# A change to a kernel

A Trainium2 kernel in Tile. Each change is traced through the code before it is run; then its result is given, and at the end why.

## The inputs

From the reference program:

~~~python
D_MODEL = 1024
BATCH = 1
SEQ = 1024
DEPTH = 1
CHUNK = 128
GM_GROUPS = 8
GM_WIDTH = 512
GM_GROUP_DIM = GM_WIDTH // GM_GROUPS
N_HEADS = 8
N_KV_HEADS = 2
HEAD_DIM = 64
Q_PER_KV = N_HEADS // N_KV_HEADS
Q_WIDTH = N_HEADS * HEAD_DIM
KV_WIDTH = N_KV_HEADS * HEAD_DIM
WINDOW = 128
BLOCK = 128
N_BRANCH = 2
D_FF = ((-(-8 * D_MODEL // 3) + 255) // 256) * 256
IN_WIDTH = 2 * GM_WIDTH + Q_WIDTH + 2 * KV_WIDTH + N_BRANCH * D_MODEL
N_MOD = 6
EPS = 1e-6
NEG_INF = -1e30
kernel_name = "hybrid_gmlp_swa_alibi_adaln_encoder"
_drawn_inputs = setup_inputs
def setup_inputs(seed: int = 0) -> dict:
    key = jax.random.key(seed)
    ks = jax.random.split(key, 20)
    f32 = jnp.float32
    def nrm(k, shape, scale):
        return jax.random.normal(k, shape, f32) * scale
    def gain(k, shape):
        return 1.0 + 0.02 * jax.random.normal(k, shape, f32)
    L, D = DEPTH, D_MODEL
    return {
        "x": nrm(ks[0], (BATCH, SEQ, D), 1.0),
        "c": nrm(ks[1], (BATCH, D), 1.0),
        "w_ada": nrm(ks[2], (L, D, N_MOD * D), 0.5 * D ** -0.5),
        "b_ada": nrm(ks[3], (L, N_MOD * D), 0.02),
        "norm1_g": gain(ks[4], (L, D)),
        "w_in": nrm(ks[5], (L, D, IN_WIDTH), D ** -0.5),
        "gm_v_g": gain(ks[6], (L, GM_WIDTH)),
        "gm_w_s": nrm(ks[7], (L, GM_GROUPS, CHUNK, CHUNK), CHUNK ** -0.5),
        "gm_b_s": gain(ks[8], (L, GM_GROUPS, CHUNK)),
        "q_norm_g": gain(ks[9], (L, HEAD_DIM)),
        "k_norm_g": gain(ks[10], (L, HEAD_DIM)),
        "attn_sink": nrm(ks[11], (L, N_HEADS), 0.5),
        "w_a": nrm(ks[12], (L, GM_WIDTH, D), GM_WIDTH ** -0.5),
        "w_b": nrm(ks[13], (L, Q_WIDTH, D), Q_WIDTH ** -0.5),
        "w_o": nrm(ks[14], (L, D, D), D ** -0.5),
        "norm2_g": gain(ks[15], (L, D)),
        "w_ffn_in": nrm(ks[16], (L, D, 2 * D_FF), D ** -0.5),
        "w_ffn_out": nrm(ks[17], (L, D_FF, D), D_FF ** -0.5),
    }
def setup_inputs(seed=0):
    import zlib
    import numpy as np
    out = dict(_drawn_inputs(seed))
    spreads = {}
    factors = {'b_ada': 2.792,
     'norm1_g': 8.0,
     'gm_v_g': 8.0,
     'gm_b_s': 8.0,
     'q_norm_g': 8.0,
     'k_norm_g': 8.0,
     'attn_sink': 8.0,
     'norm2_g': 8.0}
    for name, (base, spread) in spreads.items():
        noise = np.random.default_rng([zlib.crc32(name.encode()), seed]).standard_normal(out[name].shape)
        drawn = base * np.exp(spread * noise) if base else spread * noise
        out[name] = __import__('jax').numpy.asarray(drawn.astype(out[name].dtype))
    for name, factor in factors.items():
        out[name] = (out[name] * factor).astype(out[name].dtype)
    return out
~~~

## The kernel

This version passes the check below. Parts that the changes do not touch are left out, as marked.

~~~python
from contextlib import ExitStack
import concourse.bass as bass
import concourse.tile as tile
from concourse import mybir
from concourse.masks import make_identity
from concourse._compat import with_exitstack
F32 = mybir.dt.float32
F32R = mybir.dt.float32r
BF16 = mybir.dt.bfloat16
AF = mybir.ActivationFunctionType
ALU = mybir.AluOpType
AX = mybir.AxisListType
PSUM = bass.MemoryType.PSUM
P = 128
D = 1024
S = 1024
KT = D // P
HALF = 512
NT = HALF // P
NB = S // P
GW = 512
GROUPS = 8
HD = 64
NH = 8
NKV = 2
QPK = NH // NKV
DFF = 2816
NF = DFF // P
EPS = 1e-6
NEG = -1e30
UNIT = 1024
FA, FB, FC = 2, 1, 4
# ... lines 33 to 39 stand in the diff
    WAIT = {"V": 0.08, "A": 0.08, "T": 0.4, "G": 0.1, "load": 3.5, "pair": 4.8, "row": 4.6, "none": 0.0, "store": 4.0}
    def __init__(self):
        self.ops, self.last, self.users = [], {}, {}
    def add(self, eng, cost, fn, reads=(), writes=()):
        n = len(self.ops)
        deps = set()
        for r in reads:
            if r in self.last:
                deps.add(self.last[r])
        for w in writes:
            deps.update(self.users.get(w, ()))
            if w in self.last:
                deps.add(self.last[w])
        for r in reads:
            self.users.setdefault(r, []).append(n)
        for w in writes:
            self.last[w], self.users[w] = n, []
        self.ops.append((eng, self.COST[cost], fn, deps, self.WAIT.get(cost, self.WAIT.get(eng))))
    def order(self, free):
        n = len(self.ops)
        late = [1e9] * n
        t = 0.0
        for i, (eng, cost, *_) in enumerate(self.ops):
            if eng == "T":
# ... lines 64 to 71 left out
        while len(start) < n:
            best = None
            for e, q in queues.items():
                for i in q[:1] if e in "TD" else q:
                    deps = self.ops[i][3]
                    if all(j in done for j in deps):
                        at = max([now[e]] + [done[j] for j in deps])
                        key = (max(at, now[e] + 0.3), late[i], i)
                        if best is None or key < best[0]:
                            best = (key, e, i, at)
            _, e, i, at = best
            queues[e].remove(i)
            start[i] = at
            now[e] = at + self.ops[i][1]
            done[i] = now[e] + self.ops[i][4]
        return sorted(range(n), key=lambda i: (start[i], i))
    def run(self, free):
        for i in self.order(free):
            if self.ops[i][2] is not None:
                self.ops[i][2]()
@with_exitstack
def kernel_body(
    ctx: ExitStack,
# ... lines 95 to 100 stand in the diff
    w_ada2: bass.AP,
    w_u: bass.AP,
    w_v: bass.AP,
    w_q: bass.AP,
    w_kv: bass.AP,
    w_ga: bass.AP,
    w_gb: bass.AP,
    w_s: bass.AP,
    w_ab: bass.AP,
    w_o: bass.AP,
    w_gate: bass.AP,
    w_up: bass.AP,
    w_out: bass.AP,
    outT: bass.AP,
):
    nc = tc.nc
    in_order = [False]
    class Engine:
        def __init__(self, eng):
            self.eng = eng
        def __getattr__(self, name):
            f = getattr(self.eng, name)
            def call(*args, **kw):
# ... lines 124 to 128 left out
    V, A, G, T = (Engine(e) for e in (nc.vector, nc.scalar, nc.gpsimd, nc.tensor))
# ... lines 130 to 136 left out
    dram = ctx.enter_context(tc.tile_pool(name="dram", bufs=1, space=bass.MemoryType.DRAM))
    psum = ctx.enter_context(pool("psum", 4, space=PSUM))
# ... lines 139 to 143 left out
        return psum.tile([P, 512], F32, tag="mm", name=nm("mm"))
    def at_bank():
        return psum.tile([P, 512], F32, tag="at", name=nm("at"))
# ... lines 147 to 163 left out
    def load(dst, src):
        ins = nc.sync.dma_start(dst, src)
        if not manual[0]:
            tc.keep_in_program_order(ins)
# ... lines 168 to 178 left out
    def raw_unit(src, halves=False):
        r = wpool.tile([P, UNIT], F32, tag="raw", name=nm("raw"))
        if halves:
            load(r.rearrange("p (h c) -> p h c", h=2),
                 src.rearrange("(h a) (b c) -> (a b) h c", h=2, b=2))
        else:
            load(r, src)
# ... lines 186 to 191 left out
        (eng or V).tensor_tensor(l, r, h.bitcast(F32), op=ALU.subtract)
        return h, l
    def mm3(out, a, b, first, last):
        T.matmul(out, a[0], b[0], start=first, stop=False)
        T.matmul(out, a[0], b[1], start=False, stop=False)
        T.matmul(out, a[1], b[0], start=False, stop=last)
    ident = const.tile([P, P], F32, tag="ident", name="ident")
    make_identity(nc, ident)
    ones = const.tile([P, P], F32, tag="ones", name="ones")
    V.memset(ones, 1.0)
    zeros = const.tile([P, P], F32R, tag="zeros", name="zeros")
    V.tensor_scalar(zeros, ones, 0.0, None, op0=ALU.mult)
# ... lines 204 to 207 left out
    epsc = const.tile([P, 1], F32, tag="epsc", name="epsc")
    V.memset(epsc, EPS)
# ... lines 210 to 213 left out
    def load_cond():
        load(cc[:, :80], cols)
    def silu_rows():
        pcs = [at_bank() for _ in range(2)]
        for i in range(KT):
            T.transpose(pcs[i // 4][:, (i % 4) * P : (i % 4 + 1) * P],
# ... lines 220 to 232 left out
    def ada_dot(r, col, cast=None, then=None, dot=None):
        c1 = slice(col, col + 1)
        if dot is None:
            dot = acc_mod[:, c1]
            V.scalar_tensor_tensor(out=r, in0=r, scalar=1.0, in1=silu_c, op0=ALU.mult, op1=ALU.mult,
                                   accum_out=dot)
# ... lines 239 to 248 left out
        A.activation(mod[:, c1], dot, AF.Identity, bias=added[:, c1], scale=factor)
    def ada_pair(k):
        r = midt(F32, 2)
        if k > 3:
            load(r.rearrange("p a b -> p (a b)"), w_ada1[k])
        else:
            for i in range(2):
                load(r[:, i, :], blocks(w_ada1[k])[i])
        return r
    x1d = dram.tile([D, S], F32, tag="x1d", name="x1d")
    hd = dram.tile([2, D, HALF], F32, tag="hd", name="hd")
    cd = dram.tile([P, D], F32, tag="cd", name="cd")
    pd = dram.tile([2, KT, 2, P, HALF], F32, tag="pd", name="pd")
    md = dram.tile([2, PLAIN_GATES * P, HALF], F32, tag="md", name="md")
    NP = NF // 2
    wS = dram.tile([NP, P, 4 * HALF], F32, tag="wS", name="wS")
    tA = dram.tile([NP, P, 4 * HALF], F32, tag="tA", name="tA")
    tB = dram.tile([NP, P, 4 * HALF], F32, tag="tB", name="tB")
    sO = dram.tile([KT // 2, P, 4 * HALF], F32, tag="sO", name="sO")
    sF = dram.tile([READY, P, 4 * HALF], F32, tag="sF", name="sF")
    apool_ctx = ExitStack()
    apool = apool_ctx.enter_context(pool("apool"))
    attp = apool_ctx.enter_context(pool("attp", 6))
    silu_c = apool.tile([P, D], F32, tag="silu_c", name="silu_c")
    rows = apool.tile([P, GW + 2 * HD + NH], F32, tag="rows", name="rows")
    vgain, gq, gk = rows[:, :GW], rows[:, GW : GW + HD], rows[:, GW + HD : GW + 2 * HD]
    sinkb = rows[:, GW + 2 * HD :]
    gqk = apool.tile([P, HD], F32, tag="gqk", name="gqk")
    nsink = apool.tile([P, NH], F32, tag="nsink", name="nsink")
    bias = apool.tile([P, NH, 384], BF16, tag="bias", name="bias")
    def attention_constants():
        load(rows, rowv.partition_broadcast(P))
        tc.keep_in_program_order(V.scalar_tensor_tensor(
            out=gqk, in0=gq, scalar=HD ** -0.5, in1=gk, op0=ALU.mult, op1=ALU.mult))
        V.tensor_scalar(nsink, sinkb, -1.0, None, op0=ALU.mult)
    def bias_base():
        d0, d1 = tmp()[:, :384], tmp()[:, :384]
        G.iota(d0, pattern=[[1, 384]], base=-P, channel_multiplier=-1,
# ... lines 287 to 300 stand in the diff
    def keep_going(bank, one, zero, n):
        for _ in range(n):
            T.matmul(bank, zero, one.unsqueeze(1).to_broadcast([P, 4, P]), start=False, stop=False)
    def rstd(sums, n, r):
        ms = sm(5, "ms")
        V.tensor_scalar(ms[:, :n], sums, 1.0 / D, EPS, op0=ALU.mult, op1=ALU.add)
        G.tensor_tensor(r[:, :n], ms[:, :n], nhalf[:, :n], op=ALU.pow)
    def col_rstd(ss, n, r):
        pt = at_bank()
        for i in range(n):
            T.matmul(pt[:, i : i + 1], ss[:, i * P : (i + 1) * P], ones[:, 0:1], start=True, stop=True)
        rstd(pt[:, :n], n, r)
    def spread(r, n):
        bc = at_bank()
        for i in range(n):
            T.transpose(bc[:, i * P : (i + 1) * P], r[:, i : i + 1].to_broadcast([P, P]), ident)
        return bc[:, : n * P]
    def ss_tile():
        return small.tile([P, 640], F32, tag="ss", name=nm("ss"), bufs=1)
    rcol = [const.tile([P, 5], F32, tag=f"rcol{i}", name=f"rcol{i}") for i in range(4)]
    def sumsq(src, first, ss):
        if first:
            A.activation(ss, src, AF.Square)
        else:
            q = tmp()
            A.activation(q, src, AF.Square)
            V.tensor_tensor(ss, ss, q, op=ALU.add)
    def modulate(src, rb, k, sc, sh, hH, hL, dst):
        shift = mod[:, sh + k : sh + k + 1]
        V.scalar_tensor_tensor(out=dst, in0=src, scalar=mod[:, sc + k : sc + k + 1], in1=rb,
                               op0=ALU.mult, op1=ALU.mult)
        A.activation(hH, dst, AF.Identity, bias=shift)
        V.scalar_tensor_tensor(out=hL, in0=dst, scalar=shift, in1=hH.bitcast(F32),
                               op0=ALU.add, op1=ALU.subtract)
    def split(src, dh, dl, eng=None):
        A.copy(dh, src)
        (eng or V).tensor_tensor(dl, src, dh.bitcast(F32), op=ALU.subtract)
    def kv_norms(banks, n):
        ms = sm(10, "kms")
        i = 0
        for bk, w in banks:
            m = w // 256
            kk = tmp()[:, : 2 * P].rearrange("p (t c) -> p t c", c=P)
            A.activation(kk[:, :m, :], bk[:, :w].rearrange("p (t c) -> p t c", c=256)[:, :, :P],
                         AF.Square)
# ... lines 346 to 366 left out
    def k_transpose(i, kds):
        n = len(kds)
        pt = at_bank()
        for h in range(NKV):
            for a, kd in enumerate(kds):
                o = (h * n + a) * P
                T.transpose(pt[:, o : o + P], kd[:, h].rearrange("p a b -> p (a b)"), ident)
# ... lines 374 to 377 left out
    def q_norm(q):
        qq = tmp()
        A.activation(qq, q, AF.Square)
        ms = sm(NH, "qms")
        V.tensor_reduce(out=ms, in_=qq.rearrange("p (h d) -> p h d", d=HD), axis=AX.X, op=ALU.add)
        V.tensor_scalar(ms, ms, 1.0 / HD, EPS, op0=ALU.mult, op1=ALU.add)
        r = sm(NH, "qrs")
        G.tensor_tensor(r, ms, nhalf[:, :NH], op=ALU.pow)
        return r
    def q_mult(q, r):
        q3 = q.rearrange("p (h d) -> p h d", d=HD)
        V.tensor_tensor(q3, q3, r.unsqueeze(2).to_broadcast([P, NH, HD]), op=ALU.mult)
# ... lines 390 to 399 left out
    def q_transpose(qhls, qdst):
        for g, qhl in enumerate(qhls):
            pt = at_bank()
            for j in range(4):
                T.transpose(pt[:, j * P : (j + 1) * P].bitcast(F32R),
# ... lines 405 to 411 left out
    def scores(b, koff, kv, qs):
# ... lines 413 to 417 left out
        for j in range(QPK):
            h = kv * QPK + j
            ps = at_bank()
            T.matmul(ps[:, :n], qs[:, h, :], kbuf[:, 0, kv, kc], start=True, stop=False)
            T.matmul(ps[:, :n], qs[:, h, :], kbuf[:, 1, kv, kc], start=False, stop=True)
            lb = attp.tile([P, 384], F32, tag="lb", name=nm("lb"), bufs=8)[:, :n]
            V.tensor_tensor_reduce(
                out=lb, in0=ps[:, :n], in1=bias[:, h, c0 : c0 + n], op0=ALU.add,
                op1=ALU.min, scale=-1.0, scalar=nsink[:, h : h + 1], accum_out=nmx[:, j : j + 1],
# ... lines 427 to 429 left out
    def exps(lbs, nmx, es, kv):
        V.tensor_tensor(es, sinkb[:, kv * QPK : (kv + 1) * QPK], nmx, op=ALU.add)
        den = sm(QPK, "den")
        for j in range(QPK):
            act[0] = after(A.activation(lbs[j], lbs[j], AF.Exp, bias=nmx[:, j : j + 1], scale=-1.0,
                                        accum_out=den[:, j : j + 1]), act[0])
        act[0] = after(A.activation(es, es, AF.Exp), act[0])
        return den
    def normalise(lbs, es, den):
        V.tensor_tensor(den, den, es, op=ALU.add)
        V.reciprocal(den, den)
        for j in range(QPK):
            V.tensor_scalar(lbs[j], lbs[j], den[:, j : j + 1], None, op0=ALU.mult)
    def transposed(lbs):
        pts = []
        for c in range(0, lbs[0].shape[-1], P):
            pt = at_bank()
            for j in range(QPK):
                T.transpose(pt[:, j * P : (j + 1) * P], lbs[j][:, c : c + P], ident)
# ... lines 449 to 453 left out
    def values(b, koff, kv, pts, vts, i, oH, oL):
        lo = window(b, koff)[0]
        po = at_bank()
        for sb, pt in enumerate(pts):
            vt = vts[lo + sb]
            for e in range(2):
                T.matmul(po, vt[:, kv, :], pt[e], start=sb + e == 0,
# ... lines 461 to 476 left out
    def merged_sums(p):
        t = mid.tile([P, 2048], F32, tag="mid", name=nm("wo"))
        for i in range(2):
            load(t[:, i * UNIT : (i + 1) * UNIT], w_o[2 * p + i])
        a11, a12, a21, a22 = (t[:, i * HALF : (i + 1) * HALF] for i in range(4))
# ... lines 482 to 497 left out
    def ada_late(r, col, row):
        V.scalar_tensor_tensor(out=r, in0=r, scalar=1.0, in1=row, op0=ALU.mult, op1=ALU.mult,
                               accum_out=acc_mod[:, col : col + 1])
# ... lines 501 to 510 left out
    def ada_next(n, row=None):
        for i in range(n):
            col = ada_queue.pop(0)
            if row is None or i:
                r = raw_unit(w_ada2[col - GT1])
            else:
                r = fps[0].tile([P, UNIT], F32, tag="ru", name=nm("ru"))
                load(r, w_ada2[col - GT1])
            ada_late(r, col, silu_c if row is None else row)
    def ada_load():
        r = midt(F32, 2)
        for i in range(2):
            col = ada_queue.pop(0)
            load(r[:, i, :], w_ada2[col - GT1])
            ada_loaded.append((r[:, i, :], col))
    def halo_mod(xh, k):
        A.activation(xh[:, k, :], xh[:, k, :], AF.Identity, scale=mod[:, SC1 + k : SC1 + k + 1],
                     bias=mod[:, SH1 + k : SH1 + k + 1])
    def x_rows(hf, k):
        return xB[k * P : (k + 1) * P, :] if hf else xA[:, k * HALF : (k + 1) * HALF]
    def half(hf):
        base = hf * NT
        koff = 0 if hf == 0 else NT - 1
        if hf == 0:
            in_order[0] = True
# ... lines 536 to 542 stand in the diff
                     xA[:, k * HALF : (k + n) * HALF])
                if k == 2:
                    load_cond()
            hd_store = lambda q, f: f(
                hd[0, q * HALF : (q + 1) * HALF, :].rearrange("(a p) t -> p a t", p=P), xt2[q])
            r = ada_pair(0)
            wq0, wk0 = (wpool.tile([P, UNIT], F32, tag="raw", name=nm("raw")) for _ in range(2))
            r1 = midt(F32, 2)
            load(r1[:, 0, :], blocks(w_ada1[1])[0])
            wq_half, wk_half = (blocks(w[0]) for w in (w_q, w_kv))
            load(wq0[:, :512], wq_half[0])
            load(wk0[:, :512], wk_half[0])
            load(r1[:, 1, :], blocks(w_ada1[1])[1])
# ... lines 556 to 562 stand in the diff
            sqs = [midt(F32, 4) for _ in range(2)]
            sq = [sqs[k // 4][:, k % 4, :] for k in range(KT)]
            add = lambda i, j: V.tensor_tensor(sq[i], sq[i], sq[j], op=ALU.add)
            square = lambda k: A.activation(sq[k], xt[k], AF.Square)
            def square_dve(k):
                V.tensor_tensor(sq[k], xt[k], xt[k], op=ALU.mult)
            def column_sums(q, last=False):
                for i in range(NT):
                    T.matmul(total[:, i * P : (i + 1) * P], q[:, i * P : (i + 1) * P], ones,
                             start=False, stop=last and i == NT - 1)
            square(0)
            square(1)
            add(0, 1)
            square(2)
            A.activation(silu_col, ccol, AF.Silu)
            cond = silu_rows()
            column_sums(sq[0])
            square(3)
            ada_base(V)
            add(2, 3)
            column_sums(sq[2])
            square_dve(5)
            square(4)
            add(4, 5)
# ... lines 587 to 592 left out
            root = sm(5, "ms")
            A.activation(root[:, :NT], total.rearrange("p (a b) -> p a b", b=P)[:, :, 0], AF.Sqrt, scale=1.0 / D, bias=epsc)
            wq, wk = ([wpool.tile([P, UNIT], F32R, tag=x, name=nm(x)) for x in ("wh", "wl")]
                      for _ in range(2))
            ada_dot(r[:, 0, :], SC1)
            V.reciprocal(rcol[0][:, :NT], root[:, :NT])
# ... lines 599 to 604 left out
            for i in range(NT):
                T.transpose(rp[:, i * P : (i + 1) * P], rcol[0][:, i : i + 1].to_broadcast([P, P]), ident)
            tot4 = at_bank()
            dot1 = tot4[:, 2 * P : 3 * P]
            for i in range(KT):
                T.matmul(dot1, r1[:, 0, i * P : (i + 1) * P], silu_col[:, i : i + 1].to_broadcast([P, P]),
# ... lines 611 to 622 left out
        for k in range(KT):
            if hf == 0:
# ... lines 625 to 627 left out
                    r = ada_pair(k + 1) if k else r1
                V.scalar_tensor_tensor(
                    out=x, in0=x, scalar=mod[:, SC1 + k : SC1 + k + 1],
                    in1=rb if k else rp, op0=ALU.mult, op1=ALU.mult)
                A.activation(hH[k // 4][:, k % 4, :], x, AF.Identity, bias=sh)
                def low_part(w, w0, cs):
                    V.tensor_tensor(w[1][:, cs], w0[:, cs], w[0][:, cs].bitcast(F32), op=ALU.subtract)
                if k == 0:
                    first_cols, last_cols = slice(0, 512), slice(512, UNIT)
                    V.tensor_copy(wq[0][:, first_cols], wq0[:, first_cols])
                    low_part(wq, wq0, first_cols)
                    A.copy(wk[0][:, first_cols], wk0[:, first_cols])
                elif k == 1:
                    low_part(wk, wk0, first_cols)
                    low_part(wq, wq0, last_cols)
                elif k == 2:
                    low_part(wk, wk0, last_cols)
                if k:
                    for w, w0 in lows:
                        low_part(w, w0, slice(0, UNIT))
                lows = []
                if k == 0:
                    rb = ss_tile()[:, :HALF]
# ... lines 651 to 660 stand in the diff
                    for a in range(b.start, b.stop):
                        halo_mod(xh, a)
                    A.copy(hl4[:, b, :], xh[:, b, :])
                def halo_low(b):
                    V.tensor_tensor(hl4[:, b.start + KT : b.stop + KT, :], xh[:, b, :],
                                    hl4[:, b, :].bitcast(F32), op=ALU.subtract)
                def halo_products(b, wk):
                    for a in range(b.start, b.stop):
                        o = (a % 4) * 256
                        mm3(kps[NT], (hl4[:, a, :], hl4[:, KT + a, :]),
# ... lines 671 to 692 stand in the diff
                if k == 0:
                    A.copy(wq[0][:, last_cols], wq0[:, last_cols])
                elif k == 1:
# ... lines 696 to 705 stand in the diff
                        wk = w_next
                    else:
                        wq_next = w_next
                if k == KT - 2:
                    load(cd, silu_c)
                if k == KT - 1:
                    hd_store(0, load)
            elif k == 0:
                wq, wk = early.pop(0), early.pop(0)
            if hf == 1:
                if k in (0, 2, 4):
                    wq_raw = raw_unit(w_q[k // 2 + 1])
                if k == 2:
                    wk_raw = raw_unit(w_kv[1])
                if k == 4:
                    wk = unit(None, V, wk_raw)
                if k in (1, 3, 5):
                    wq_next = unit(None, V, wq_raw)
                for _ in range((0, 3, 3, 2, 2, 2, 2, 2)[k]):
                    ada_late(*ada_loaded.pop(0), silu_c)
                if k < 7:
                    ada_load()
            sts = [(hH[k // 4][:, k % 4, t * P : (t + 1) * P], hL[k // 4][:, k % 4, t * P : (t + 1) * P])
                   for t in range(NT)]
            ksts = sts if hf == 0 else sts[1:]
            oq, ok = (k % 2) * 512, (k % 4) * 256
            q_parts = [(qps[t], sts[t], wq, oq, 512, True, True) for t in range(NT)]
            k_parts = [(kps[t], ksts[t], wk, ok, 256, hf == 1, hf == 1 or t % 2)
                       for t in range(len(ksts))]
            for group in ((q_parts, k_parts) if hf == 1 and k == 4 else (q_parts + k_parts,)):
                if hf == 0:
                    if k == 4:
                        passes, late = [(e, q_parts) for e in range(3)], [(e, k_parts) for e in range(3)]
                    elif k == 0:
                        passes, late = [(0, group), (2, group), (1, q_parts)], [(1, k_parts)]
                    else:
                        passes, late = [(0, q_parts)] + late + [(0, k_parts), (1, group), (2, group)], []
                elif k == 0:
                    passes = [(e, part) for part in (q_parts[:3], q_parts[3:], k_parts) for e in (None, 2)]
# ... lines 745 to 764 stand in the diff
        if hf == 0:
            attention_constants()
            hd_store(1, ordered_store)
        vts = {}
        if hf == 1:
            G.tensor_copy(kbuf[:, :, :, 0 : 2 * P], kbuf[:, :, :, 3 * P : 5 * P].bitcast(F32))
            vts[0], vts[1] = halo_v[3], halo_v[4]
        qs = [midt(F32R, 16), midt(F32R, 16)]
        wvs = [unit(w_v[0], V)]
        in_order[0] = True
        qraw = midt(F32, 4)
# ... lines 776 to 787 stand in the diff
            for t in range(NT):
                cols = slice(t * P, (t + 1) * P)
                mm3(vps[t], (hH[k // 4][:, k % 4, cols], hL[k // 4][:, k % 4, cols]),
                     (wv[0][:, o : o + 512], wv[1][:, o : o + 512]), k == 0, k == KT - 1)
        srcs = [w_u[k] for k in range(4)] + [w_gb[0], w_ga[0], w_gb[1], w_ga[1], w_s]
        srcs += [w_ab[0], w_ab[1]]
        units = []
        ups = []
        gates0 = []
        due = [0]
        def prepare(eng=G):
            if srcs:
                units.append(unit(srcs.pop(0), eng))
        def begin_unit():
            r = raw_unit(srcs.pop(0))
            h, l = (wpool.tile([P, UNIT], F32R, tag=x, name=nm(x)) for x in ("wh", "wl"))
            A.copy(h, r)
            units.append((h, l))
            return lambda: V.tensor_tensor(l, r, h.bitcast(F32), op=ALU.subtract)
        def prepare_due():
            for _ in range(due[0]):
                prepare()
            due[0] = 0
        def gate_part(wg, pg, ks):
# ... lines 812 to 819 left out
        def u_filler(k, ts):
            wu = units[k // 2]
            if not ups:
                ups.extend(mm_bank() for _ in range(NT))
            o = (k % 2) * 512
            for t in ts:
                cols = slice(t * P, (t + 1) * P)
                mm3(ups[t], (hH[k // 4][:, k % 4, cols], hL[k // 4][:, k % 4, cols]),
                     (wu[0][:, o : o + 512], wu[1][:, o : o + 512]), k == 0, k == KT - 1)
            if k == KT - 1:
                for t in ts:
                    A.copy(ut[:, t, :], ups[t])
            if k % 2 and ts[-1] == NT - 1:
                due[0] += 1
        def gate_filler(i, ks):
            if ks[0] == 0:
                gates0.append(mm_bank())
            gate_part(units[4 + i], gates0[i], ks)
            if ks[-1] == KT - 1 and i < 2:
                due[0] += 1
        fillers = [(u_filler, k, (t, t + 1)) for k in range(KT) for t in (0, 2)]
        fillers += [(gate_filler, i, (k, k + 1)) for i in range(4) for k in range(0, KT, 2)]
        def fill(n):
            for _ in range(n):
                if fillers:
                    f = fillers.pop(0)
# ... lines 846 to 853 stand in the diff
        if hf == 0:
            halo_v.update(vts)
        v_product(1)
        wvs.append(unit(w_v[2], V))
        qr += [q_norm(qraw[:, t, :]) for t in range(2, NT)]
        kdt = mid.tile([P, 2048], F32, tag="mid", name=nm("kd")).rearrange(
            "p (t h a d) -> p t h a d", h=NKV, a=2, d=HD)
        scale_k = lambda ts: [k_scale(kraw[t], kr[:, 2 * t : 2 * t + 2], kdt[:, t]) for t in ts]
        turn_k = lambda t, n: k_transpose(t + 2 * hf, [kdt[:, i] for i in range(t, t + n)])
        scale_k((0, 1))
        v_product(2)
        q_mult(qraw[:, 0, :], qr[0])
        v_product(3)
        q0 = q_split(qraw[:, 0, :])
        turn_k(0, 2)
        scale_k(range(2, nkv))
        wvs.append(unit(w_v[3], V))
        q_mult(qraw[:, 1, :], qr[1])
        v_product(4)
        vH = midt(F32R, GROUPS)
        vL = midt(F32R, GROUPS)
        ut = midt(F32, NT)
        oH = midt(F32R, 4)
        oL = midt(F32R, 4)
# ... lines 878 to 884 left out
        for t in range(NT):
# ... lines 886 to 889 left out
            if t < NT - 1:
# ... lines 891 to 893 left out
                if t == NT - 2:
                    A.activation(sm(QPK, "es"), ones[:, :QPK], AF.Exp)
                    sc = q_step(0)
                v_product(5 + t)
# ... lines 898 to 913 left out
        for s in range(nw):
# ... lines 915 to 933 left out
            if s == nw - 1:
                for vg in vgs:
                    act[0] = after(A.activation(vg, vg, AF.Gelu_apprx_tanh), act[0])
                for t, vg in enumerate(vgs[:3]):
                    V.tensor_tensor_reduce(
                        out=stream("hs"), in0=vg, in1=vg, op0=ALU.mult, op1=ALU.add,
                        scale=1.0, scalar=0.0, accum_out=vr[:, t : t + 1])
# ... lines 941 to 943 left out
            if s == nw - 1:
                A.activation(stream("hs"), vgs[3], AF.Square, accum_out=vr[:, 3:])
# ... lines 946 to 955 left out
        for t, vg in enumerate(vgs):
            cs = slice(t * HD, (t + 1) * HD)
            v3 = vg.rearrange("p (g d) -> p g d", d=HD)
            A.activation(vH[:, :, cs], v3, AF.Identity, scale=vr[:, t : t + 1])
# ... lines 960 to 984 left out
        def gate_act(pg):
            sg = tmp()
            A.activation(sg, pg, AF.Tanh, scale=0.5)
# ... lines 988 to 990 left out
        for ct in range(4):
            pt = at_bank()
            for t in range(NT):
                T.transpose(pt[:, t * P : (t + 1) * P], ut[:, t, ct * P : (ct + 1) * P], ident)
# ... lines 995 to 1000 left out
        for d in range(KT):
# ... lines 1002 to 1019 left out
            if hf == 1 and d < 3:
                for t, h, q in (tokens_raw[:2], tokens_raw[2:3], tokens_raw[3:])[d]:
                    load(t, hd[h, q * HALF : (q + 1) * HALF, :].rearrange("(a p) t -> p a t", p=P))
            wab = wabs[d]
            ms = []
            for j, (o, br) in enumerate(((512, (oH, oL)), (0, (gH, gL)))):
# ... lines 1026 to 1030 left out
                if hf == 0 and (d, j) == (4, 1):
                    col_rstd(ssn, NT, rcol[1])
                if hf == 0 and (d, j) == (5, 0):
                    rb = spread(rcol[1], NT)
# ... lines 1035 to 1055 left out
            if d < 4:
                if d == 0:
                    ssn = ss_tile()[:, :HALF]
                    xs = [midt(F32, 4), midt(F32, 4)]
                    for q in range(2):
                        load(xs[q], xB[q * HALF : (q + 1) * HALF, :].rearrange("(a p) t -> p a t", p=P))
# ... lines 1062 to 1065 left out
            if d == 4:
                h_next.extend([[hid(), hid()], [hid(), hid()]])
# ... lines 1068 to 1077 left out
    Q = HALF
# ... lines 1079 to 1081 left out
        V.tensor_tensor(l, src, h.bitcast(F32), op=ALU.subtract)
# ... lines 1083 to 1095 left out
    def tokens_begin():
        x0, x1, m0, m1 = (midt(F32, 4) for _ in range(4))
        tokens_raw.extend(((m0, 1, 0), (x0, 0, 0), (x1, 0, 1), (m1, 1, 1)))
# ... lines 1099 to 1107 left out
        def t2_sum(k):
# ... lines 1109 to 1111 left out
            A.activation(b22h[:, k, :], x1[:, k, :], AF.Identity, bias=shift(k + 4))
# ... lines 1113 to 1180 left out
    def multiply(w, part, t, o, first):
        for k in range(4):
# ... lines 1183 to 1185 left out
            for j, (p, q) in enumerate(((h, x), (h, y), (l, x))):
                T.matmul(o, p, q, start=first and k + j == 0, stop=k == 3 and j == 2,
                         skip_group_check=True)
    def gate_products(hH, hL):
# ... lines 1190 to 1192 left out
        def load_p(d):
            out = {}
            if d < KT:
                for hf in (0, 1):
                    for g in (0, 1):
                        t = out[hf, g] = stream("xs" if hf else "hs")
                        load(t, pd[hf, d, g])
# ... lines 1200 to 1203 left out
        tokens.extend(tokens_late)
# ... lines 1205 to 1208 left out
        def ready_load(f):
            t = mid.tile([P, 2048], F32, tag="mid", name=nm("rf"))
            for i, w in enumerate((w_gate, w_up)):
                load(t[:, i * UNIT : (i + 1) * UNIT], w[f])
            ready.append(t)
        def ready_sum(f, n):
            t = ready[f]
            a11, a12, a21, a22 = (t[:, i * HALF : (i + 1) * HALF] for i in range(4))
            out, a, b = ((a22, a21, a22), (a21, a11, a21), (a11, a22, a11), (a12, a11, a12))[n]
            V.tensor_tensor(out, a, b, op=ALU.add)
            if n == 3:
                for i, q in enumerate((a11, a22, a12, a21)):
                    store(sF[f][:, i * HALF : (i + 1) * HALF], q)
# ... lines 1222 to 1227 left out
        for d in GD:
            banks = {}
            for i, (u, part, t, b, first) in enumerate(STEPS):
# ... lines 1231 to 1295 left out
                if i == 1:
                    V.tensor_tensor(s, bank, s, op=ALU.add)
                    A.activation(s, s, AF.Tanh, scale=0.5)
                elif i == 4:
                    V.tensor_tensor(c22, bank, c22, op=ALU.add)
                    A.activation(c22, c22, AF.Tanh, scale=-0.5)
# ... lines 1302 to 1304 left out
                elif i == 5:
                    V.tensor_tensor(v, bank, v, op=ALU.add)
                    A.activation(v, v, AF.Tanh, scale=0.5)
                    if d == KT - 1:
                        t1_low(1)
                elif i == 6:
                    c21 = tmp()
                    A.activation(c21, bank, AF.Tanh, scale=-0.5)
# ... lines 1313 to 1319 left out
    def out_products(merged):
# ... lines 1321 to 1333 left out
        add = plan.add
# ... lines 1335 to 1341 left out
            add("V", "v512", lambda: V.tensor_tensor(t[1][:, k, :], src[:, k, :],
                                                     t[0][:, k, :].bitcast(F32), op=ALU.subtract),
                [f"{sname}{k}", f"{name}h{k}"], [f"{name}l{k}"])
# ... lines 1345 to 1364 left out
        def fetch(key, parts):
            r = f"raw{count['raw'] % 3}"
            count["raw"] += 1
            def go():
                tiles[key] = wpool.tile([P, UNIT], F32, tag="raw", name=nm("raw"))
                for cs, src in parts:
                    load(tiles[key][:, cs], src)
            add("D", "load" if len(parts) == 1 else "pair", go, [], [r])
            return r
        def make(key, parts, to=None):
# ... lines 1375 to 1384 left out
            add("V", "v1024", lambda: split_low(tiles[key], *units[key]), [r, w + "h"], [w + "l"])
            names[key] = w
        names, fetched = {}, {}
        lo_, hi_, all_ = slice(0, HALF), slice(HALF, UNIT), slice(0, UNIT)
        def need(kind, p):
            if kind == "0":
                make((kind, p), [(all_, w_o[2 * p])])
            elif kind == "B":
                make((kind, p), [(cs, w_o[2 * (p + i) + 1][:, HALF:]) for i, cs in enumerate((lo_, hi_))])
            else:
                i = "AC".index(kind)
                make((kind, p), [(cs, sO[p][:, (2 * j + i) * HALF : (2 * j + i + 1) * HALF])
# ... lines 1397 to 1404 left out
        def product(p, name):
# ... lines 1406 to 1414 left out
            add("T", "mm", go, [w + "h", w + "l"] + [f"{t}{x}{k}" for x in "hl" for k in KS],
                ["b" + str(p) if b == "b" else "a" + str(p)])
        def accumulate(get, tn, p, b, sc, d, through=False):
            bank = f"{'b' if b == 'b' else 'a'}{p}"
            if through:
# ... lines 1420 to 1422 left out
                def copy():
                    tiles[key] = tmp()
                    A.activation(tiles[key], banks[p, b], AF.Identity, scale=sc[:, d : d + 1])
# ... lines 1426 to 1438 left out
        def square(get, tn, hf, d):
            if hf not in seen:
                seen.add(hf)
                def go():
                    sq[hf] = ss_tile()[:, :HALF]
                    A.activation(sq[hf], get(), AF.Square)
                add("A", "a512", go, [tn], ["ss"])
            else:
# ... lines 1447 to 1449 left out
                def go():
                    tiles[key] = tmp()
                    A.activation(tiles[key], get(), AF.Square)
                add("A", "a512", go, [tn], [q])
                add("V", "v512", lambda: V.tensor_tensor(sq[hf], sq[hf], tiles[key], op=ALU.add),
                    [q], ["ss"])
            add("G", "store", lambda: store(x1d[d * P : (d + 1) * P, hf * HALF : (hf + 1) * HALF], get()),
# ... lines 1457 to 1460 left out
        for p in range(NPAIR):
            add("D", "load", lambda p=p: load(c11[p], x_rows(0, 2 * p)), [], [f"c{p}"])
# ... lines 1463 to 1476 left out
        def new_rows(hf, q, old):
# ... lines 1478 to 1481 left out
            add("D", "none", go, [], [f"{old}{k}" for k in KS] + [f"{'gh'[hf]}{d}" for d in range(4 * q, 4 * q + 4)])
            for d in range(4 * q, 4 * q + 4):
                if hf or d % 2:
                    add("D", "row", lambda d=d: load(row(hf, d), x_rows(hf, d)), [], [rn(hf, d)])
        def even_rows(q):
            for d in (4 * q, 4 * q + 2):
                add("D", "row", lambda d=d: load(row(0, d), x1d[d * P : (d + 1) * P, :HALF]),
# ... lines 1489 to 1497 left out
        for n, (p, name) in enumerate(second):
# ... lines 1499 to 1507 left out
            elif n == 7:
                add("D", "none", new_firsts, [], [f"T2{x}{k}" for x in "hl" for k in KS]
# ... lines 1510 to 1527 left out
        def col_sums():
            norm["pt"] = at_bank()
            for i in range(NT):
                T.matmul(norm["pt"][:, i : i + 1], sq[0][:, i * P : (i + 1) * P], ones[:, 0:1],
                         start=True, stop=True)
        def root_ms():
            norm["ms"] = sm(5, "ms")
            V.tensor_scalar(norm["ms"][:, :NT], norm["pt"][:, :NT], 1.0 / D, EPS, op0=ALU.mult, op1=ALU.add)
        def root():
            G.tensor_tensor(rcol[2][:, :NT], norm["ms"][:, :NT], nhalf[:, :NT], op=ALU.pow)
        def spread_out():
            norm["rb"] = spread(rcol[2], NT)
# ... lines 1540 to 1546 left out
        def norm_high(k):
            x, hi, _, shift = second_norm(k)
            A.activation(hi, x, AF.Identity, bias=shift)
# ... lines 1550 to 1554 left out
        for n, (p, name) in enumerate(third):
            product(p, name)
            if n == 0:
                add("T", "few", col_sums, ["ss"], ["pt"])
                add("V", "small", root_ms, ["pt"], ["ms"])
                add("G", "pow", root, ["ms"], ["rcol"])
            elif n == 1:
                add("T", "few", spread_out, ["rcol"], ["rb"])
# ... lines 1563 to 1576 left out
        for q in range(2):
            add("T", "mm", None, [f"h{x}{k}" for x in "hl" for k in range(4 * q, 4 * q + 4)]
                + [names["g", 0] + x for x in "hl"], [])
        add("T", "few", None, ["ss"], [])
        plan.run({"V": 4.9, "A": 3.6, "T": 0.0})
        sums.extend((sq[0], sq[1]))
        early.extend(units[k, i] for k in "fg" for i in range(2))
# ... lines 1584 to 1715 left out
        V.tensor_tensor(out, a, b, op=ALU.add)
# ... lines 1717 to 1722 left out
        V.scalar_tensor_tensor(out=x[:, k, :], in0=x[:, k, :], scalar=mod[:, SC2 + col : SC2 + col + 1],
                               in1=rb, op0=ALU.mult, op1=ALU.mult)
# ... lines 1725 to 1729 left out
    def t2_sum(k):
        V.scalar_tensor_tensor(out=X0[:, k, :], in0=X1[:, k, :], scalar=SHA(k + 4),
                               in1=X0[:, k, :], op0=ALU.add, op1=ALU.add)
        A.activation(T2[0][:, k, :], X0[:, k, :], AF.Identity, scale=-1.0)
    def t2_low(k):
        V.scalar_tensor_tensor(out=T2[1][:, k, :], in0=X0[:, k, :], scalar=-1.0,
                               in1=T2[0][:, k, :].bitcast(F32), op0=ALU.mult, op1=ALU.subtract)
    def t34_sum(q, k):
        m = h2m[q][:, k, :]
        V.scalar_tensor_tensor(out=m, in0=X0[:, k, :], scalar=SHA(k + 4 * q), in1=m,
                               op0=ALU.subtract, op1=ALU.subtract)
# ... lines 1741 to 1743 left out
        V.scalar_tensor_tensor(out=t[1][:, k, :], in0=X1[:, k, :], scalar=SHA(k + 4),
                               in1=t[0][:, k, :].bitcast(F32), op0=ALU.add, op1=ALU.subtract)
    def b22_high(k):
        A.activation(BLK["B22"][0][:, k, :], X1[:, k, :], AF.Identity, bias=SHA(k + 4))
# ... lines 1748 to 1782 left out
    def prepare(to, n=99):
# ... lines 1784 to 1822 left out
    with tc.manual_schedule():
# ... lines 1824 to 1836 left out
        col_rstd(sums[1], NT, rcol[3])
# ... lines 1838 to 1842 left out
        rb = spread(rcol[3], NT)
# ... lines 1844 to 1857 left out
        for f, i in steps:
# ... lines 1859 to 1887 left out
            if f >= EARLY:
# ... lines 1889 to 1891 left out
                if e < NP and p == 5:
                    later.extend(lambda e=e, p=p: out_sums(e, p) for p in range(4))
# ... lines 1894 to 1904 left out
        def load_acc(q, hf):
            acc[q][hf] = midt(F32, 4)
            pool_dma(acc[q][hf], x1d[q * HALF : (q + 1) * HALF, hf * HALF : (hf + 1) * HALF]
                .rearrange("(a p) t -> p a t", p=P))
        def load_first_acc(d):
            if d == 0:
                acc[0][0] = midt(F32, 4)
            dma(acc[0][0][:, d, :], x1d[d * P : (d + 1) * P, :HALF])
        def put(q, hf, d, cs=slice(0, Q)):
            (dma if (q, hf) == (0, 1) else pool_dma)(
                outT[(4 * q + d) * P : (4 * q + d + 1) * P, hf * HALF + cs.start : hf * HALF + cs.stop],
# ... lines 1916 to 1955 left out
        def step_mm(n, d, cs=slice(0, Q), out=None):
# ... lines 1957 to 1962 left out
            for j, (p, q) in enumerate(((0, 0), (0, 1), (1, 0))):
                T.matmul(o[:, cs], w[p][:, ds], w[q][:, ts], start=opens and j == 0,
# ... lines 1965 to 2009 left out
def _layout(inputs):
# ... lines 2011 to 2014 left out
    def tm(w, kk):
        k, n = w.shape
        return w.reshape(k // 128 // kk, kk, 128, n).transpose(0, 2, 1, 3).reshape(-1, 128, kk * n)
    def col(v):
        return v.reshape(-1, 128).T
    a = {k: np.asarray(v) for k, v in inputs.items()}
    x = a["x"][0]
    xt = x.T
    w_in = a["w_in"][0]
    w_b = a["w_b"][0].reshape(2, 4, 64, 1024).transpose(1, 0, 2, 3).reshape(512, 1024)
    w_f = a["w_ffn_in"][0]
    ada = a["w_ada"][0].T.reshape(6, 8, 128, 1024)
    ada1 = ada[[1, 0]].transpose(1, 2, 0, 3).reshape(8, 128, 2048)
    ada1[1, :, :1024] = ada[1, 1].reshape(128, 8, 128).transpose(2, 1, 0).reshape(128, 1024)
    def two_blocks(w):
        n = w.shape[1] // 2
        return np.concatenate([w[:, :n], w[:, n:]]).reshape(w.shape)
    for k in range(4):
        ada1[k] = two_blocks(ada1[k])
    w_q, w_kv = tm(w_in[:, 1024:1536], 2).copy(), tm(w_in[:, 1536:1792], 4).copy()
    for w in (w_q, w_kv):
        w[0] = two_blocks(w[0])
    out = {
# ... lines 2038 to 2043 stand in the diff
                                a["attn_sink"][0]]),
        "w_ada1": ada1,
        "w_ada2": ada[2:].reshape(32, 128, 1024),
        "w_u": tm(w_in[:, 0:512], 2),
        "w_v": tm(w_in[:, 512:1024], 2),
        "w_q": w_q,
        "w_kv": w_kv,
        "w_ga": ft(w_in[:, 1792:2816]),
        "w_gb": ft(w_in[:, 2816:3840]),
        "w_s": a["gm_w_s"][0].transpose(2, 0, 1).reshape(128, 1024),
        "w_ab": np.concatenate([ft(a["w_a"][0]), ft(w_b)], axis=2),
        "w_o": ft(a["w_o"][0]),
        "w_gate": ft(w_f[:, :2816]),
        "w_up": ft(w_f[:, 2816:]),
        "w_out": a["w_ffn_out"][0].reshape(22, 128, 1024),
    }
    return {k: np.ascontiguousarray(v) for k, v in out.items()}
def kernel(**inputs):
    import numpy as _np
    import concourse.bacc as _bacc
    import concourse.tile as _tile
    from concourse import mybir as _mybir
    from concourse.bass_utils import run_bass_kernel_spmd as _run
# ... lines 2067 to 2076 left out
    return _np.ascontiguousarray(got.T)[None]
~~~

## The check

Each version is built for the chip and then run in the instruction-level simulator with its race detector on. The run must end, and the outputs must be finite and agree with the reference within bounds. A version can fail by a data race, a semaphore race, a deadlock, NaN or inf, wrong values, a read of memory that it has not written, or a refusal by the build. The simulator fills memory that was never written with NaN and refuses most reads of bytes that still belong to an earlier tile. Tile gives a tile its slot at its first write; tiles of one tag take their slots in the order in which the code first writes them, while other ready work may be reordered; a deadlock over slots is found when the kernel is built. The race detector takes semaphore waits and drains, with what follows from them, as order. Queue order serves between TensorE's matmuls and transposes, except in the row-tile case below; on another engine it does not order a compute instruction's write after an earlier compute instruction's read, whatever the distance. It also counts as data races, when nothing orders them, two engines on one PSUM bank and 32-partition quadrant, reads included; two matmuls from different row tiles of one tiling mode into one bank and quadrant; and two Pool instructions in which different Q7 cores both read or both write the same 16 partitions, the cores being counted from each operand's start partition. A wait on an engine's compute instruction covers its earlier compute instructions. Most reads of SBUF or PSUM bytes last written under another tensor's name are refused, padding included.

## Change 1, to the kernel above

~~~diff
--- before.py
+++ after.py
@@ -33,7 +33,8 @@
 PLAIN_GATES = 2
 READY = 2
 ZEROS = (9, 1)
-BIAS = 4
+BIAS = 2
+FAR = 1e33
 class Plan:
     COST = {"v512": 0.6, "v1024": 1.14, "p512": 0.66, "a512": 0.52, "a1024": 0.95, "small": 0.2,
             "load": 0.4, "pair": 0.8, "row": 0.4, "none": 0.0, "store": 0.6, "mm": 2.72, "few": 0.45, "pow": 1.5}
@@ -95,6 +96,7 @@
     tc: tile.TileContext,
     xA: bass.AP,
     xB: bass.AP,
+    xT: bass.AP,
     cols: bass.AP,
     rowv: bass.AP,
     w_ada1: bass.AP,
@@ -287,14 +289,16 @@
                allow_small_or_imprecise_dtypes=True)
         V.tensor_scalar(d1, d0, -1.0, None, op0=ALU.mult)
         V.tensor_tensor(d0, d0, d1, op=ALU.max)
-        V.tensor_scalar(d1, d0, float(P), NEG, op0=ALU.is_gt, op1=ALU.mult)
-        return d0, d1
-    def build_bias(d0, d1, heads):
-        for h in heads:
-            V.scalar_tensor_tensor(
-                out=bias[:, h, :], in0=d0, scalar=-(2.0 ** -(h + 1)), in1=d1, op0=ALU.mult,
-                op1=ALU.add,
-            )
+        V.tensor_scalar(d1, d0, float(P), FAR, op0=ALU.is_gt, op1=ALU.mult)
+        V.tensor_tensor(d0, d0, d1, op=ALU.add)
+        return d0
+    def build_bias(dist):
+        for h in range(NH):
+            slope = -(2.0 ** -(h + 1))
+            if h < BIAS:
+                A.mul(bias[:, h, :], dist, slope)
+            else:
+                V.tensor_scalar(bias[:, h, :], dist, slope, None, op0=ALU.mult)
     kbuf = apool.tile([P, 2, NKV, 5 * P], F32R, tag="kbuf", name="kbuf")
     def open_bank(bank, one, zero):
         T.matmul(bank, zero, one.unsqueeze(1).to_broadcast([P, 4, P]), start=True, stop=False)
@@ -536,7 +540,7 @@
             xt2 = [midt(F32, 4) for _ in range(2)]
             xt = [xt2[k // 4][:, k % 4, :] for k in range(KT)]
             halo = midt(F32, 16)
-            xh, qh = halo[:, :KT, :], halo[:, KT:, :]
+            xh, rows_h = halo[:, :KT, :], halo[:, KT:, :].rearrange("p a b -> p (a b)")
             hl4 = midt(F32R, 16)
             for k, n in ((0, 2), (2, 2), (4, 2), (6, 1), (7, 1)):
                 load(xt2[k // 4][:, k % 4 : k % 4 + n, :].rearrange("p a b -> p (a b)"),
@@ -556,7 +560,7 @@
             load(wq0[:, 512:], wq_half[1])
             base_bias = bias_base()
             A.activation(sm(QPK, "es"), ones[:, :QPK], AF.Silu)
-            build_bias(*base_bias, range(BIAS))
+            build_bias(base_bias)
             total = at_bank()
             open_bank(total, zeros, zeros)
             keep_going(total, zeros, zeros, ZEROS[0])
@@ -651,10 +655,6 @@
                     A.copy(rb, rp)
                     kbk.append(at_bank())
                     kps = [kbk[t // 2][:, (t % 2) * 256 : (t % 2 + 1) * 256] for t in range(nkv)]
-                elif k == 2:
-                    A.activation(qh, xh, AF.Square)
-                elif k == 3:
-                    A.activation(root[:, NT:], tot4[:, 0:1], AF.Sqrt, scale=1.0 / D, bias=epsc)
                 def halo_four(b):
                     V.tensor_tensor(xh[:, b, :], xh[:, b, :],
                                     tot4[:, P : 2 * P].unsqueeze(1).to_broadcast([P, 4, P]), op=ALU.mult)
@@ -671,22 +671,21 @@
                             [w[:, o : o + 256] for w in wk], a == 0, a == KT - 1)
                 fours = slice(0, 4), slice(4, 8)
                 if k == KT // 2:
+                    wk_halo = wk
+                elif k == KT - 2:
+                    load(rows_h, xT[:P, :])
+                    load(xh.rearrange("p a b -> p (a b)"), xA[:, KT * HALF :])
+                elif k == KT - 1:
                     halo_four(fours[0])
-                    wk_halo = wk
-                elif k == KT - 1:
-                    halo_four(fours[1])
                 src = w_kv[1] if k == 4 else w_q[(k + 1) // 2] if k % 2 and k < KT - 1 else None
                 if src is not None:
                     raw = raw_unit(src)
                     w_next = [wpool.tile([P, UNIT], F32R, tag=x, name=nm(x)) for x in ("wh", "wl")]
                 if k == 1:
                     load(wk0[:, 512:], wk_half[1])
-                    load(xh.rearrange("p a b -> p (a b)"), xA[:, KT * HALF :])
                 cast = (w_next[0], raw) if src is not None else None
                 if k < KT - 1:
                     ada_dot(r[:, 0, :], SC1 + k + 1, cast, dot=None if k else dot1[:, :1])
-                if k == 3:
-                    V.reciprocal(rcol[0][:, NT:], root[:, NT:])
                 V.scalar_tensor_tensor(out=hL[k // 4][:, k % 4, :], in0=x, scalar=sh,
                                        in1=hH[k // 4][:, k % 4, :].bitcast(F32),
                                        op0=ALU.add, op1=ALU.subtract)
@@ -696,10 +695,13 @@
                     A.copy(wk[0][:, last_cols], wk0[:, last_cols])
                 if k < KT - 1:
                     ada_dot(r[:, 1, :], SH1 + k + 1)
-                if k == KT - 1:
-                    build_bias(*base_bias, range(BIAS, NH))
-                if k in (KT // 2, KT - 1):
-                    halo_low(fours[k == KT - 1])
+                if k == KT - 2:
+                    A.activation(rows_h, rows_h, AF.Square, accum_out=root[:, NT:])
+                    A.activation(root[:, NT:], root[:, NT:], AF.Sqrt, scale=1.0 / D, bias=epsc)
+                    V.reciprocal(rcol[0][:, NT:], root[:, NT:])
+                elif k == KT - 1:
+                    halo_low(fours[0])
+                    halo_four(fours[1])
                 if src is not None:
                     lows.append((w_next, raw))
                     if k == 4:
@@ -745,20 +747,15 @@
                 else:
                     passes = ((None, group), (2, group))
                 for p, (e, part) in enumerate(passes):
-                    if (hf, k, p) == (0, 2, 1):
-                        for a in range(KT):
-                            T.matmul(tot4[:, 0:1], qh[:, a, :], ones[:, 0:1], start=a == 0, stop=a == KT - 1)
-                    elif (hf, k, p) == (0, 3, len(passes) - 1):
+                    if (hf, k, p) == (0, KT - 1, 0):
                         T.transpose(tot4[:, P : 2 * P], rcol[0][:, NT:].to_broadcast([P, P]), ident)
                     for ps, st, w, o, n, first, last in part:
                         for e1 in ((0, 1) if e is None else (e,)):
                             T.matmul(ps, st[e1 // 2], w[e1 % 2][:, o : o + n],
                                      start=k + e1 == 0 and first,
                                      stop=bool(k == KT - 1 and e1 == 2 and last))
-            if hf == 0 and k == KT // 2:
+            if hf == 0 and k == KT - 1:
                 halo_products(fours[0], wk_halo)
-            if hf == 0 and k == KT - 1:
-                halo_products(fours[1], wk)
             if k % 2 == 1 and k < KT - 1:
                 wq = wq_next
         in_order[0] = False
@@ -776,12 +773,14 @@
         for t in range(NT):
             (V.tensor_copy if t % 2 else A.copy)(qraw[:, t, :], qps[t])
         kraw, banks = [], []
-        for b in range(3):
+        def copy_k(b):
             w = 512 if hf == 0 and b < 2 else 256
             r = attp.tile([P, 512], F32, tag="pt", name=nm("kraw"), bufs=6)
             (V.tensor_copy if b % 2 else A.copy)(r[:, :w], kbk[b][:, :w])
             banks.append((r, w))
-            kraw += [r[:, i : i + 256] for i in range(0, w, 256)]
+            kraw.extend(r[:, i : i + 256] for i in range(0, w, 256))
+        for b in range(2 + hf):
+            copy_k(b)
         def v_product(k):
             wv = wvs[k // 2]
             o = (k % 2) * 512
@@ -846,8 +845,13 @@
                     f[0](*f[1:])
         vps = [mm_bank() for _ in range(NT)]
         wvs.append(unit(w_v[1], V))
+        if hf == 0:
+            halo_low(fours[1])
+        v_product(0)
+        if hf == 0:
+            halo_products(fours[1], wk)
+            copy_k(2)
         kr = kv_norms(banks, nkv)
-        v_product(0)
         qr = [q_norm(qraw[:, t, :]) for t in range(2)]
         for t in range(nkv):
             vts[t + 2 * hf] = v_tile(kraw[t][:, P : 2 * P])
@@ -2038,6 +2042,7 @@
         "xA": np.concatenate([xt[:, t].reshape(8, 128, -1).transpose(1, 0, 2).reshape(128, -1)
                               for t in (slice(0, 512), slice(512, 640))], axis=1),
         "xB": xt[:, 512:],
+        "xT": x[512:],
         "cols": np.concatenate([col(a["b_ada"][0]), col(a["norm1_g"][0]), col(a["norm2_g"][0]),
                                 a["gm_b_s"][0].T, col(a["c"][0])], axis=1),
         "rowv": np.concatenate([a["gm_v_g"][0], a["q_norm_g"][0], a["k_norm_g"][0],
~~~

### Trace

1. The diff, hunk by hunk.
 - Constants: `BIAS` 4 to 2, new `FAR = 1e33`.
 - Signature: new input `xT`.
 - `bias_base` adds `FAR` into `d0` and returns one tile. `build_bias` fills all 8 heads of the BF16 `bias`, two on ScalarE and six on VectorE.
 - `halo`: its upper half becomes `rows_h`, `[P, 1024]`.
 - The call `build_bias(base_bias)` does every head early.
 - k == 2 and k == 3: Square into `qh` and Sqrt of `tot4[:, 0:1]` removed.
 - k == 4 only keeps `wk_halo`; k == 6 loads `rows_h` and `xh`; k == 7 calls `halo_four(fours[0])`. The k == 1 load of `xh` and the k == 3 reciprocal go.
 - k == 6: Square with `accum_out=root[:, NT:]`, Sqrt, reciprocal. k == 7: `halo_low(fours[0])`, `halo_four(fours[1])`.
 - Pass loop: the `tot4[:, 0:1]` matmuls go; the transpose into `tot4[:, P:2P]` moves from (0, 3, last) to (0, 7, 0). First-half halo products move to the end of k = 7.
 - `copy_k(b)`: bank 2 for half 0 is deferred.
 - After the loop: `halo_low(fours[1])`, `v_product(0)`, second halo products, `copy_k(2)`.
 - `_layout`: `xT = x[512:]`.

2. Bias values. Inside the window, `d1` is 0 and `d0 + 0` is the exact distance. Outside, it is 1e33 plus at most a few hundred, so 1e33 in fp32. Times the slopes 2^-1 to 2^-8 this gives -5e32 to about -3.9e30, finite in BF16. `scores` negates it and `exps` uses `scale=-1.0`, so the exponent argument is hugely negative and the result is 0. Does any sum overflow fp32? The largest magnitude is 5e32 against 3.4e38, so none does. ScalarE and VectorE both read an SBUF tile and write SBUF slices; the operands are legal. `d0` is now released earlier than before, which eases the `tmp()` slots.

3. `xT` and the shapes. `x` is `[1024, 1024]`, tokens by features, so `xT[:P, :]` is tokens 512 to 639. The transposed halo `xA[:, KT * HALF :]` is built from `slice(512, 640)`: the same tokens. `midt(F32, 16)` is used with `KT` = 8 entries in each half and `[P, 4, P]` broadcasts, so each half is 8 by 128 = 1024 columns, matching `rows_h`. Summing squares along the free dimension of a token row gives that token's sum over 1024 features, in `root[:, 4:5]`; Sqrt with 1/D and eps, then reciprocal, is the intended statistic. One partition per token is also what the old `tot4[:, 0:1]` matmul produced.

4. Order of the statistic. `load(rows_h, ...)` at k = 6 comes earlier in the code than the Square at k = 6, then Sqrt, then `V.reciprocal(rcol[0][:, NT:], ...)`. Each reads what the preceding line wrote, and Tile tracks those dependencies. `root` is the tile already used at `root[:, :NT]`, and no new `sm(5, "ms")` is printed between. This chain holds.

5. The consumer of the statistic. `halo_four(b)` reads `tot4[:, P : 2 * P]` in `V.tensor_tensor(xh[:, b, :], xh[:, b, :], tot4[:, P : 2 * P]...)`. The writer is `T.transpose(tot4[:, P : 2 * P], rcol[0][:, NT:]...)`. Is the writer issued first? Before the change:
 - k = 3, last pass: the transpose.
 - k = 4: `halo_four(fours[0])`, and at k = 7 `halo_four(fours[1])`. Writer first.

 After the change:
 - k = 6: the statistic only; the pass loop's condition is false, since k is not 7.
 - k = 7, `hf == 0` body: `halo_four(fours[0])`, then `halo_low(fours[0])` and `halo_four(fours[1])`.
 - k = 7, later in the same trip: `sts`, `q_parts`, `passes`, then `for p, (e, part) in enumerate(passes)` with `(hf, k, p) == (0, KT - 1, 0)`: the transpose.

 Both reads stand before the only printed write.

6. Could a deferral rescue that? `halo_four` is a plain function whose body issues the VectorE instruction at the call; it is not handed to `Plan` or a list. Tile derives dependencies from the traced order, so the later transpose becomes a write after those reads, never their producer. Reordering cannot put it first.

7. Could those bytes hold something useful already? `tot4 = at_bank()` comes anew from tag `at`. Its printed writes are `dot1 = tot4[:, 2 * P : 3 * P]`, 128 columns beyond the range, and formerly `tot4[:, 0:1]`. Columns 128 to 255 have no printed writer before k = 7. Lines 611 to 622 are left out, but the original needed the range only for this transpose. With 4 slots in tag `at` and `total`, two `pcs` banks and others drawn earlier, the bytes are either an earlier tile's or never written. Either is an illegal read, certain on every schedule.

8. Weight slots. `wk_halo` now lives from k = 0 to the end of k = 7. Pairs first written under `wh`/`wl` meanwhile: w_q[1] at k = 1, w_q[2] at k = 3, w_kv[1] at k = 4, w_q[3] at k = 5. At k = 5 the live pairs are `wk_halo`, w_q[2], w_kv[1] and the new w_q[3], four in all. The count of `wpool` slots is left out, so a slot deadlock at build can be neither shown nor excluded.

9. The remaining places. `halo_products(fours[0], wk_halo)` at k = 7 uses a == 0 as first, and `fours[1]` closes at a == 7. `kps[4]` sits in `kbk[2]`, alone there, so the group left open across `v_product(0)`, which writes `mm` banks, is not disturbed; the Trainium skill's page "PSUM — Partial Sum Buffer" clears bits only in the bank written. `copy_k(2)` follows the last product, and `kv_norms` follows `copy_k(2)`. After the loop `wk` is still w_kv[1], the right unit for a = 4 to 7.

10. Weighing. The certain fault is the read of `tot4[:, P:2P]` at k = 7 before the transpose of the same trip. It stops the run as a read of unwritten or stale PSUM. A slot deadlock at build would come earlier but rests on an unseen count, and NaN would be the label only if the read itself were let through. The forecast is a refused read.

Verdict before the run: it reads memory that it has not written, or goes out of bounds (chance of passing: 4 in 100).

### Result

The version read memory that it had not written, or went out of bounds.

~~~text
RuntimeError: Attempt to read data for psum tensor at_25_239 (id: 7) accessed memory that's potentially conflicting with
  - at_12_161 (line 148, id: 1)
~~~

## Trying a fix

Steps 5 and 7 found it. The refused tensor `at_25_239` (id 7) is likely `tot4`, read in `halo_four(fours[0])`; `at_12_161` (id 1) is the bank's earlier tile, whose bytes remain because the transpose follows. The repair must put that write between the reciprocal and that call.

~~~diff
--- before.py
+++ after.py
@@ -748,5 +748,5 @@
                     passes = ((None, group), (2, group))
                 for p, (e, part) in enumerate(passes):
-                    if (hf, k, p) == (0, KT - 1, 0):
+                    if (hf, k, p) == (0, KT - 2, len(passes) - 1):
                         T.transpose(tot4[:, P : 2 * P], rcol[0][:, NT:].to_broadcast([P, P]), ident)
                     for ps, st, w, o, n, first, last in part:
~~~

At k = 6 the body computes `rcol[0][:, NT:]`, and the last of four passes then transposes it, so both `halo_four` calls at k = 7 have their producer. The failing version reached its run, so the slot counts built; the move adds no tile. TensorE now waits for the `rows_h` load one trip earlier, after work that does not need it. A value fault hidden behind the refused read remains the main risk. Chance of passing: 88 in 100.

The patched version passed the check.

The run confirms that a producer traced before both `halo_four` calls is enough for this check; the patched version was not run on a chip. That the refused tensor is `tot4` was marked likely, since its number is not printed. The patch cures the fault and keeps the change. In it the last pass of k = 6 queues behind the transpose. Just before `halo_four(fours[0])` was another place.

## Why change 1 failed

The rule comes from the check: most reads of bytes last written under another tensor's name are refused, this VectorE read among them. Tile takes a write traced after the reads only as a later overwrite, never as their producer. In the original kernel the transpose stood in the last pass of k = 3 and the first `halo_four` at k = 4.

A run on a chip would be harmed: by the code's order the halo tokens would be scaled by stale PSUM contents (not run).

The trace in hindsight. The forecast was right. Steps 5 and 6 decided it, and they hold. Step 7 left open whether the bytes were an earlier tile's or never written; the message points to an earlier tile. Step 8 left a slot deadlock open because the `wpool` count is not printed; its four live pairs recount correctly. The failing version was built and reached its run, and the patched version keeps those lifetimes and passes, so that doubt is closed. One detail in step 2 is off: the largest sum is not 5e32 but the 1e33 that `bias_base` forms in `d0`, which does not overflow fp32 either.

To carry over. When a producer and its consumers are moved to later trips of a loop, place each within the trip's body and check that the write is still traced before the first read: here, the pass loop comes after the trip's VectorE calls.
